# A change to a kernel

A Trainium2 kernel in Tile for eight cores. Each change is traced through the code before it is run; then its result is given, and at the end why.

## The inputs

From the reference program:

~~~python
D_MODEL = 1024
BATCH = 1
SEQ = 2048
DEPTH = 1
CTX_LEN = 256
GRID_W = 64
D_FOURIER = 512
N_FOURIER_GROUPS = 4
FOURIER_GROUP = D_FOURIER // N_FOURIER_GROUPS
D_RET = 512
N_RET_HEADS = 4
RET_HEAD_DIM = D_RET // N_RET_HEADS
D_MIX = D_FOURIER + D_RET
IN_SPLITS = (D_FOURIER, 2 * D_FOURIER, 2 * D_FOURIER + D_RET,
             2 * D_FOURIER + 2 * D_RET, 2 * D_FOURIER + 3 * D_RET)
D_IN = 2 * D_FOURIER + 4 * D_RET
RET_CHUNK = 128
ROPE_BASE = 10000.0
QK_SCALE = RET_HEAD_DIM ** -0.5
EPS = 1e-6
kernel_name = "hymba_fnet_retnet_prefix_dit_block"
_drawn_inputs = setup_float32
def setup_float32(seed: int = 0) -> dict:
    key = jax.random.key(0)
    ks = jax.random.split(key, 16)
    n = jax.random.normal
    base_gamma = 1.0 - 2.0 ** (-5.0 - np.arange(N_RET_HEADS, dtype=np.float32))
    base_logit = jnp.asarray(np.log(base_gamma / (1.0 - base_gamma)), jnp.float32)
    return {
        "x": n(ks[0], (BATCH, SEQ, D_MODEL), jnp.float32),
        "c": n(ks[1], (BATCH, D_MODEL), jnp.float32),
        "ctx": n(ks[2], (BATCH, CTX_LEN, D_MODEL), jnp.float32),
        "c_ctx": n(ks[3], (D_MODEL,), jnp.float32),
        "w_ada": n(ks[4], (DEPTH, D_MODEL, 3 * D_MODEL), jnp.float32) * (0.5 * D_MODEL ** -0.5),
        "b_ada": n(ks[5], (DEPTH, 3 * D_MODEL), jnp.float32) * 0.01,
        "g_pre": 1.0 + 0.02 * n(ks[6], (DEPTH, D_MODEL), jnp.float32),
        "g_post": 1.0 + 0.02 * n(ks[7], (DEPTH, D_MODEL), jnp.float32),
        "w_in": n(ks[8], (DEPTH, D_MODEL, D_IN), jnp.float32) * D_MODEL ** -0.5,
        "w_fourier": n(ks[9], (DEPTH, N_FOURIER_GROUPS, FOURIER_GROUP, FOURIER_GROUP), jnp.float32) * FOURIER_GROUP ** -0.5,
        "decay_logit": base_logit[None, None, :] + 0.05 * n(ks[10], (DEPTH, 2, N_RET_HEADS), jnp.float32),
        "ret_gn_gain": 1.0 + 0.02 * n(ks[11], (DEPTH, D_RET), jnp.float32),
        "w_out": n(ks[12], (DEPTH, D_MIX, D_MODEL), jnp.float32) * D_MIX ** -0.5,
    }
def setup_float32(seed=0):
    import zlib
    import numpy as np
    out = dict(_drawn_inputs(seed))
    spreads = {}
    factors = {'b_ada': 4.183, 'g_pre': 5.489, 'g_post': 8.0, 'ret_gn_gain': 8.0}
    for name, (base, spread) in spreads.items():
        noise = np.random.default_rng([zlib.crc32(name.encode()), seed]).standard_normal(out[name].shape)
        drawn = base * np.exp(spread * noise) if base else spread * noise
        out[name] = __import__('jax').numpy.asarray(drawn.astype(out[name].dtype))
    for name, factor in factors.items():
        out[name] = (out[name] * factor).astype(out[name].dtype)
    return out
def setup_inputs():
    return {k: jnp.asarray(v).astype(jnp.bfloat16) for k, v in setup_float32(0).items()}
~~~

## The kernel

This version passes the check below.

~~~python
import contextlib
import math
import numpy as np
import ml_dtypes
from concourse import mybir, bass
from concourse.libnrt import PhysicalAddress, get_dma_mask_from_physical, logical_to_physical_core_id
BF = mybir.dt.bfloat16
F32 = mybir.dt.float32
ACT = mybir.ActivationFunctionType
ALU = mybir.AluOpType
ENG = mybir.EngineType
GROUP = [list(range(8))]
EPS = 1e-6
DEPTH = 3
def input_shard_spec():
    ax = ("core_a", "core_b", "hbm")
    return {"w_ada": (None, None, ax), "b_ada": (None, ax)}
def _chunk(r):
    return r // 2 + 8 * (r % 2)
def _consts():
    bf = ml_dtypes.bfloat16
    p = np.arange(128)
    dft = np.zeros((8, 128, 4, 2, 129), np.float32)
    phase = np.zeros((8, 128, 2, 2, 66), np.float32)
    li = np.concatenate([np.arange(0, 129, 2), np.arange(1, 128, 2)])
    for r in range(8):
        n = 128 * np.arange(4)[None, :, None] + p[:, None, None]
        l = 128 * _chunk(r) + li
        ang = np.pi * (((2 * n + 1) * l[None, None, :]) % 4096) / 2048
        dft[r, :, :, 0, :] = np.cos(ang)
        dft[r, :, :, 1, :] = np.sin(ang)
        for a, part in enumerate((l[:65], l[65:])):
            phase[r, :, 0, a, :len(part)] = np.cos(np.pi * part / 2048)
            phase[r, :, 1, a, :len(part)] = np.sin(np.pi * part / 2048)
    inv = 10000.0 ** (-np.arange(32, dtype=np.float32) / 32)
    rot = np.zeros((8, 128, 2, 2, 128), np.float32)
    for r in range(8):
        for t in range(2):
            pos = 128 * (15 - _chunk(r) if t else _chunk(r)) + p
            ar = (pos // 64)[:, None] * inv[None, :]
            ac = (pos % 64)[:, None] * inv[None, :]
            rot[r, :, t, 0, :] = np.concatenate([np.cos(ar), np.cos(ar), np.cos(ac), np.cos(ac)], 1)
            rot[r, :, t, 1, :] = np.concatenate([-np.sin(ar), np.sin(ar), -np.sin(ac), np.sin(ac)], 1)
    a128 = 2 * np.pi * ((p[:, None] * p[None, :]) % 128) / 128
    cm = np.concatenate([np.eye(128), np.cos(a128) / 512, -np.sin(a128) / 512], 1)
    d = p[None, :] - p[:, None]
    cols = np.stack([127 - p, p, 255 - p, p, 127 - p, 128 + p], 1)
    cd = np.concatenate([np.maximum(d, 0), np.maximum(-d, 0),
                         np.broadcast_to(p + 1, (128, 128)), np.broadcast_to(128 - p, (128, 128))], 1)
    dp = np.concatenate([dft.reshape(8, 128, 1032), phase.reshape(8, 128, 264)], 2)
    return dp.astype(bf), rot.reshape(8, 128, 512).astype(bf), np.concatenate([cm, cols], 1).astype(bf), cd.astype(bf)
def kernel(tc, ins, outs):
    nc = tc.nc
    x, ctx = ins["x"][0], ins["ctx"][0]
    w_ada, b_ada = ins["w_ada"][0], ins["b_ada"][0]
    w_in, w_out = ins["w_in"][0], ins["w_out"][0]
    out = outs[0][0]
    dft_np, rot_np, cm_np, cd_np = _consts()
    cd_d = nc.inline_tensor(cd_np, name="cd_tab")
    dft_d = nc.inline_tensor(dft_np, name="dft_tab")
    rot_d = nc.inline_tensor(rot_np, name="rot_tab")
    cm_d = nc.inline_tensor(cm_np, name="cm_tab")
    with tc.sbuf_pool(name="sb", bufs=1) as sb, tc.sbuf_pool(name="wk", bufs=2) as wk, \
            tc.psum_pool(name="ps", bufs=1) as ps, \
            tc.manual_schedule(engines={ENG.PE, ENG.Activation, ENG.DVE, ENG.Pool, ENG.SP}):
        def pa(name, shape=(128, 512), dt=F32):
            return ps.tile(list(shape), dt, name=name, tag="a", bufs=6)
        def pt(name, shape, dt=BF):
            return ps.tile(list(shape), dt, name=name, tag="t", bufs=2)
        cs = sb.tile([128, 8, 2], BF, name="cs")
        cst = sb.tile([128, 2, 8], BF, name="cst")
        wa = sb.tile([128, 8, 384], BF, name="wa", tag="s1")
        cm = sb.tile([128, 262], BF, name="cm")
        cd = sb.tile([128, 512], BF, name="cd")
        vrow = sb.tile([32, 128], BF, name="vrow")
        dl = sb.tile([128, 2, 4], BF, name="dl")
        xt = sb.tile([128, 2, 1024], BF, name="xt")
        ct = sb.tile([128, 1, 1024], BF, name="ct", tag="ct")
        wpair = [sb.tile([128, 2, 8, 512], BF, name="w%d" % i, tag="w%d" % i) for i in range(3)]
        W_V, W_K, W_F, W_Q, W_FG, W_RG = (wpair[0][:, 0], wpair[0][:, 1], wpair[1][:, 0], wpair[1][:, 1],
                                          wpair[2][:, 0], wpair[2][:, 1])
        wo = sb.tile([128, 8, 1024], BF, name="wo")
        wc = sb.tile([128, 8, 256], BF, name="wc", tag="wcz")
        dftp = sb.tile([128, 1296], BF, name="dftp")
        dft = dftp[:, 0:1032].rearrange("p (a b c) -> p a b c", a=4, b=2)
        phase = dftp[:, 1032:1296].rearrange("p (s a l) -> p s a l", s=2, a=2)
        rot = sb.tile([128, 2, 2, 128], BF, name="rot")
        wf = sb.tile([128, 4, 128], BF, name="wf")
        eps = sb.tile([128, 1], F32, name="eps")
        lnsc = sb.tile([128, 1], F32, name="lnsc")
        warm = sb.tile([128, 1], F32, name="warm")
        adall = sb.tile([128, 8, 6], F32, name="adall")
        rb1 = sb.tile([128, 8, 2, 128], BF, name="rb1")
        rb2 = sb.tile([128, 8, 2, 128], BF, name="rb2")
        fe = sb.tile([128, 8, 4, 256], BF, name="fe")
        hTp = sb.tile([128, 8, 256], BF, name="hTp")
        cin = sb.tile([128, 2, 64], F32, name="cin")
        idt = sb.tile([128, 128], BF, name="idt")
        zz = sb.tile([128, 512], BF, name="zz", tag="zz")
        mhalf = sb.tile([128, 4], F32, name="mhalf")
        stack = contextlib.ExitStack()
        nc.gpsimd.memset(vrow[:], 0.0)
        nc.vector.memset(zz[:], 0.0)
        nc.vector.memset(eps[:], EPS)
        nc.vector.memset(mhalf[:], -0.5)
        nc.vector.memset(lnsc[:], -0.5 * math.log(128.0))
        apid = nc.scalar.partition_id()
        row0 = apid // 2 * 128 + (apid % 2) * 1024
        nc.scalar.dma_start(out=xt[:, 0, :], in_=x[bass.ds(row0, 128), :])
        nc.gpsimd.dma_start(out=vrow[20:23, :], in_=b_ada.rearrange("(a f) -> a f", f=128))
        nc.gpsimd.dma_start(out=vrow[0:8, :], in_=ins["g_pre"][0].rearrange("(a f) -> a f", f=128))
        nc.gpsimd.dma_start(out=vrow[8:16, :], in_=ins["g_post"][0].rearrange("(a f) -> a f", f=128))
        nc.gpsimd.dma_start(out=dl[:].rearrange("p a b -> p (a b)"), in_=ins["decay_logit"][0].rearrange("a b -> (a b)").partition_broadcast(128))
        nc.gpsimd.dma_start(out=vrow[24:28, :], in_=ins["ret_gn_gain"][0].rearrange("(a f) -> a f", f=128))
        sb1 = sb.tile([128, 8, 2, 128], BF, name="sb1", tag="sbx")
        nc.scalar.activation(warm[:], eps[:], ACT.Exp)
        ccx = stack.enter_context(tc.collective(replica_groups=GROUP, shared_outs=[adall[:], rb1[:], fe[:], rb2[:], hTp[:], cin[:]], sems=6))
        inflight = []
        def load(o, i, after=None):
            dma = nc.sync.dma_start(out=o, in_=i)
            deps = []
            if len(inflight) >= DEPTH + 6:
                deps.append(inflight[-DEPTH].ins.name)
            if after is not None:
                deps.append(after.ins.name)
            for d in deps:
                tc.add_manual_dep(dma.ins, d, mybir.DependencyInfo(mybir.DependencyClass.Sync, mybir.DependencyReason.DATA))
            inflight.append(dma)
        wav = w_ada.rearrange("(p j) n -> p j n", p=128)
        load(wa[:, 0:4], wav[:, 0:4])
        nc.sync.dma_start(out=cst[:, 0, :], in_=ins["c"][0].rearrange("(p j) -> p j", p=128))
        nc.sync.dma_start(out=cst[:, 1, :], in_=ins["c_ctx"].rearrange("(p j) -> p j", p=128))
        load(idt[:], cm_d[:, 0:128])
        load(wa[:, 4:8], wav[:, 4:8])
        pid = nc.sync.partition_id()
        nc.sync.dma_start(out=xt[:, 1, :], in_=x[bass.ds(1920 - (pid // 2 * 128 + (pid % 2) * 1024), 128), :])
        win = w_in.rearrange("(k p) n -> p k n", p=128)
        def load_w(o, col, after=None, halves=(0, 1)):
            for h in halves:
                load(o[:, 4 * h:4 * h + 4], win[:, 4 * h:4 * h + 4, col:col + 512], after if h == halves[0] else None)
        load(W_V[:, 0:2], win[:, 0:2, 2048:2560])
        load(W_V[:, 2:4], win[:, 2:4, 2048:2560])
        def loads_a(ada_done):
            load_w(W_V, 2048, ada_done, halves=(1,))
            load(cm[:], cm_d[:, 128:390])
            load_w(W_K, 1536)
            load(wf[:], ins["w_fourier"][0].rearrange("g c d -> c g d"))
            load(ct[:, 0, :], ctx[bass.ds((pid % 2) * 128, 128), :])
            nc.sync.dma_start(out=rot[:].rearrange("p a b c -> p (a b c)"), in_=rot_d[bass.ds(pid, 1)][0])
            nc.sync.dma_start(out=cd[:], in_=cd_d[:, :])
            load(W_F[:, :, 0:256], win[:, :, bass.ds((pid % 2) * 256, 256)])
            load_w(W_Q, 1024)
            load_w(W_FG, 512, halves=(0,))
        def loads_b(sb1_done, fsd_done, f_done):
            load(dftp[:], dft_d[bass.ds(pid, 1)][0], sb1_done)
            load_w(W_FG, 512, fsd_done, halves=(1,))
            load_w(W_RG, 2560, f_done, halves=(0,))
        def loads_c(scan_done):
            load_w(W_RG, 2560, scan_done, halves=(1,))
            wov = w_out.rearrange("(k p) n -> p k n", p=128)
            for h in range(4):
                load(wo[:, 2 * h:2 * h + 2], wov[:, 2 * h:2 * h + 2])
        def filler(n):
            fl = pa("fl")
            for _ in range(n):
                nc.tensor.matmul(fl[:], zz[:, 0:128], zz[:], start=True, stop=True)
        ident = idt[:]
        def row_stats(src, name):
            ss = sb.tile([128, 1], F32, name=name + "ss")
            j0 = wk.tile([128, 1024], BF, name="j0", tag="junk", bufs=1)
            for t in range(1):
                nc.scalar.activation(j0[:], src[:, t, :], ACT.Square, scale=1.0 / 32, accum_out=ss[:, t:t + 1])
            return ss
        def row_rstd(ss):
            nc.gpsimd.tensor_scalar(ss[:], ss[:], EPS, None, ALU.add)
            nc.gpsimd.tensor_tensor(ss[:], ss[:], mhalf[:, 0:1], ALU.pow)
        def normalize(src, ss, name):
            xn = sb.tile([128, 1, 1024], BF, name=name + "xn", tag="xn")
            nc.vector.tensor_scalar(xn[:, 0, :], src[:, 0, :], ss[:], None, ALU.mult)
            return xn
        def normalize_early(src, name):
            xn = sb.tile([128, 2, 1024], BF, name=name + "xn", tag="xn")
            j0 = wk.tile([128, 1024], BF, name="j0", tag="junk", bufs=1)
            j1 = wk.tile([128, 1024], BF, name="j1", tag="junk2", bufs=1)
            ss = [sb.tile([128, 3], F32, name=name + "ss%d" % t) for t in range(2)]
            def stats(t):
                nc.scalar.activation(j0[:, 0:512], src[:, t, 0:512], ACT.Square, scale=1.0 / 32, accum_out=ss[t][:, 0:1])
                nc.vector.scalar_tensor_tensor(j1[:, 0:512], src[:, t, 512:1024], 1.0 / 1024, src[:, t, 512:1024], ALU.mult, ALU.mult,
                                               accum_out=ss[t][:, 1:2])
            def rstd(t):
                nc.gpsimd.tensor_scalar(ss[t][:, 2:3], ss[t][:, 0:1], EPS, ss[t][:, 1:2], ALU.add, ALU.add)
                nc.gpsimd.tensor_tensor(ss[t][:, 2:3], ss[t][:, 2:3], mhalf[:, 0:1], ALU.pow)
            def scale(t):
                nc.vector.tensor_scalar(xn[:, t, :], src[:, t, :], ss[t][:, 2:3], None, ALU.mult)
            return xn, stats, rstd, scale
        def flip(xn, t, alloc):
            tps = [alloc("tp", (128, 4, 128), BF) for q in range(2)]
            for k in range(8):
                nc.tensor.transpose(tps[k % 2][:, k // 2, :], xn[:, t, 128 * k:128 * k + 128], ident)
            return tps
        def modulate(tps, which, dst, both, ks=range(8)):
            for k in ks:
                tp = tps[k % 2][:, k // 2, :]
                if k % 2 == 0 or not both:
                    nc.vector.tensor_scalar(dst[:, k], tp, smul[:, k, which:which + 1], sadd[:, k, which:which + 1],
                                            ALU.mult, ALU.add)
                else:
                    nc.scalar.activation(dst[:, k], tp, ACT.Identity, bias=sadd[:, k, which:which + 1],
                                         scale=smul[:, k, which:which + 1])
        abps = []
        def channel_tables():
            for i in range(2):
                abps.append(pa("abp"))
                nc.tensor.matmul(abps[i][:], cm[:, 128 * i:128 + 128 * i], wf[:].rearrange("p g d -> p (g d)"), start=True, stop=True)
        filler(8)
        lg = sb.tile([128, 2, 4], F32, name="lg")
        lt = sb.tile([128, 2, 4], F32, name="lt")
        kd = sb.tile([128, 2, 4], F32, name="kd")
        csf = sb.tile([128, 2, 8], F32, name="csf")
        nc.scalar.activation(csf[:], cst[:], ACT.Exp, scale=-1.0)
        nc.vector.tensor_scalar(csf[:], csf[:], 1.0, None, ALU.add)
        nc.vector.reciprocal(csf[:], csf[:])
        nc.vector.tensor_tensor(cs[:].rearrange("p j c -> p c j"), csf[:], cst[:], ALU.mult)
        vc = sb.tile([128, 32], F32, name="vc")
        xn, x_stats, x_rstd, x_scale = normalize_early(xt, "x")
        x_stats(0)
        x_rstd(0)
        ada_ps = pa("ada_ps", (128, 3, 2))
        for j in range(8):
            if j == 4:
                filler(3)
                vps = pa("vps", (128, 32), BF)
                nc.tensor.transpose(vps[:], vrow[:], ident[0:32, 0:32])
                nc.vector.tensor_copy(vc[:], vps[:])
            for b in range(3):
                am = nc.tensor.matmul(ada_ps[:, b, :], wa[:, j, 128 * b:128 * b + 128], cs[:, j, :], start=j == 0 and b == 0, stop=j == 7,
                                 skip_group_check=True)
        x_scale(0)
        ada = sb.tile([128, 3, 2], F32, name="ada")
        ada_done = nc.vector.tensor_tensor(ada[:], ada_ps[:], vc[:, 20:23].unsqueeze(2).to_broadcast([128, 3, 2]), ALU.add)
        loads_a(ada_done)
        x_stats(1)
        filler(2)
        tps0 = flip(xn, 0, pt)
        inc = ccx.remote_dma_broadcast_einops(adall[:], ada[:].rearrange("p a b -> p (a b)"), remote_sem=ccx.sems[0],
                                              repeat="R p f -> S p R f")
        x_rstd(1)
        ccx.wait_inc(ccx.sems[0], inc, acquire=[adall[:]])
        gpid = nc.gpsimd.partition_id()
        ghd = gpid // 2
        av = adall[:].rearrange("p r (b c) -> p (r b) c", c=2)
        smul = sb.tile([128, 8, 2], F32, name="smul")
        sadd = sb.tile([128, 8, 2], F32, name="sadd")
        nc.vector.scalar_tensor_tensor(smul[:], av[:, 8:16, :], 1.0, vc[:, 0:8].unsqueeze(2).to_broadcast([128, 8, 2]),
                                       ALU.add, ALU.mult)
        nc.vector.tensor_copy(sadd[:], av[:, 0:8, :])
        gcol = sb.tile([128, 8], BF, name="gcol")
        nc.vector.tensor_tensor(gcol[:], av[:, 16:24, 0], vc[:, 8:16], ALU.mult)
        gts = [pa("gt") for i in range(2)]
        for k in range(8):
            nc.tensor.matmul(gts[k // 4][:, 128 * (k % 4):128 * (k % 4) + 128], gcol[:, k:k + 1].to_broadcast([128, 128]), ident,
                             start=True, stop=True)
        hT = sb.tile([128, 8, 256], BF, name="hT")
        modulate(tps0, 0, hT[:, :, 0:128], True, range(4))
        x_scale(1)
        modulate(tps0, 0, hT[:, :, 0:128], True, range(4, 8))
        vps = [pa("vp") for t in range(2)]
        def project_v(t, ks):
            for k in ks:
                nc.tensor.matmul(vps[t][:], hT[:, k, 128 * t:128 * t + 128], W_V[:, k, :], start=k == 0, stop=k == 7)
        project_v(0, range(2))
        tps1 = flip(xn, 1, pa)
        modulate(tps1, 0, hT[:, :, 128:256], True)
        gtab = sb.tile([128, 1024], BF, name="gtab")
        for i in range(2):
            nc.scalar.copy(gtab[:, 512 * i:512 * i + 512], gts[i][:])
        nc.vector.tensor_scalar(lg[:], dl[:], 0.0, None, ALU.min)
        nc.vector.tensor_scalar(lt[:], dl[:], 0.0, None, ALU.max)
        nc.vector.tensor_tensor(lt[:], lg[:], lt[:], ALU.subtract)
        nc.scalar.activation(lt[:], lt[:], ACT.Exp)
        nc.scalar.activation(lt[:], lt[:], ACT.Ln, bias=1.0)
        nc.vector.tensor_tensor(lg[:], lg[:], lt[:], ALU.subtract)
        nc.vector.tensor_tensor(kd[:], lg[:], cm[:, 256:258].unsqueeze(2).to_broadcast([128, 2, 4]), ALU.mult)
        kdb = sb.tile([128, 2, 4], BF, name="kdb")
        nc.scalar.activation(kdb[:], kd[:], ACT.Exp)
        hTr = sb.tile([128, 8, 128], BF, name="hTr")
        nc.vector.tensor_copy(hTr[:], hT[:, :, 128:256][:, :, ::-1])
        own = sb.tile([128, 2], F32, name="own")
        nc.gpsimd.tensor_copy(own[:].unsqueeze(2), lg[:, :, bass.ds(ghd, 1)])
        kdc = sb.tile([128, 2], F32, name="kdc")
        nc.gpsimd.tensor_tensor(kdc[:], cm[:, bass.ds(258 + 2 * (gpid % 2), 2)], own[:], ALU.mult)
        def to_partner(dst, src, sem):
            ns = set()
            for arm in tc.SwitchCoreId([ENG.Pool]):
                r = arm.logical % 8
                peer = logical_to_physical_core_id(arm.logical - r + (r ^ 1), arm.node_id_4, trn_type="TRN2")
                pp = PhysicalAddress.from_phys(peer)
                mask = get_dma_mask_from_physical(arm.pa.phys, peer)
                ns.add((bin(mask).count("1"), bin(get_dma_mask_from_physical(peer, arm.pa.phys)).count("1")))
                ccx.remote_dma(dst, src(r), remote_sem=sem, pid=pp.pnc, routing_id=pp.rid, dma_engine_mask=mask)
            assert len(ns) == 1 and len(set(list(ns)[0])) == 1, ns
            return list(ns)[0][0]
        def project(w, t, name, src=None):
            pp = pa(name)
            for k in range(8):
                nc.tensor.matmul(pp[:], hTr[:, k, :] if src is hTr else hT[:, k, 128 * t:128 * t + 128], w[:, k, :], start=k == 0, stop=k == 7)
            return pp
        vb = sb.tile([128, 2, 512], BF, name="vb")
        vs = sb.tile([128, 2, 4, 2, 2, 64], BF, name="vs", tag="vs")
        project_v(0, range(2, 4))
        project_v(1, range(4))
        project_v(0, range(4, 8))
        project_v(1, range(4, 8))
        for t in range(2):
            nc.scalar.copy(vb[:, t, :], vps[t][:])
            for d in range(2):
                nc.vector.tensor_tensor(vs[:, t, :, :, d, :], vb[:, t, :].rearrange("p (h e c) -> p h e c", h=4, e=2),
                                        kdb[:, d, :].unsqueeze(2).unsqueeze(3).to_broadcast([128, 4, 2, 64]), ALU.mult)
        rots = {}
        def rotary(w, t, r, eng, early=False):
            qp = project(w, t, "qp")
            qb = wk.tile([128, 512], BF, name="qb", tag="qb")
            nc.scalar.copy(qb[:], qp[:])
            rots[t] = qb, r, eng
            if not early:
                rotary_rest(t)
        def rotary_rest(t, steps=(0, 1)):
            qb, r, eng = rots[t][:3]
            if 0 in steps:
                t1 = wk.tile([128, 512], BF, name="t1", tag="t1")
                t2 = wk.tile([128, 512], BF, name="t2", tag="t2")
                rots[t] += (t1, t2)
                eng.tensor_tensor(t1[:].rearrange("p (h d) -> p h d", h=4), qb[:].rearrange("p (h d) -> p h d", h=4),
                                  rot[:, t, 0, :].unsqueeze(1).to_broadcast([128, 4, 128]), ALU.mult)
                tv = t2[:].rearrange("p (h a s i) -> p h a s i", h=4, a=2, s=2)
                qv = qb[:].rearrange("p (h a s i) -> p h a s i", h=4, a=2, s=2)
                sv = rot[:, t, 1, :].rearrange("p (a s i) -> p a s i", a=2, s=2)
                for s in range(2):
                    eng.tensor_tensor(tv[:, :, :, s, :], qv[:, :, :, 1 - s, :],
                                      sv[:, :, s, :].unsqueeze(1).to_broadcast([128, 4, 2, 32]), ALU.mult)
            if 1 in steps:
                t1, t2 = rots[t][3:]
                eng.tensor_tensor(r[:, t, :], t1[:], t2[:], ALU.add)
        nc.gpsimd.tensor_copy(wc[:, :, 128:256], W_V[:, :, bass.ds(ghd * 128, 128)])
        nc.gpsimd.tensor_copy(wc[:, :, 0:128], W_K[:, :, bass.ds(ghd * 128, 128)])
        hinc = to_partner(hTp[:], lambda r: hT[:], ccx.sems[4])
        ccx.wait_inc(ccx.sems[4], hinc, acquire=[hTp[:]])
        kr = sb.tile([128, 2, 512], BF, name="kr", tag="kr")
        nc.scalar.activation(kdc[:], kdc[:], ACT.Exp)
        gam = sb.tile([128, 2], F32, name="gam")
        nc.scalar.activation(gam[:], own[:], ACT.Exp, scale=128.0)
        rotary(W_K, 0, kr, nc.vector)
        channel_tables()
        ab = sb.tile([128, 3, 4, 128], BF, name="ab")
        for i in range(2):
            nc.scalar.copy(ab[:, i].rearrange("p g d -> p (g d)"), abps[i][:])
        css = row_stats(ct, "c")
        row_rstd(css)
        cn = normalize(ct, css, "c")
        marg = sb.tile([128, 3, 4, 128], F32, name="marg", tag="s2")
        mtmp = sb.tile([128, 4, 128], F32, name="mtmp", tag="mt")
        def bh(col):
            return cd[:, col:col + 128].unsqueeze(1).to_broadcast([128, 4, 128])
        def lb(d):
            return lg[:, d, :].unsqueeze(2).to_broadcast([128, 4, 128])
        nc.gpsimd.tensor_tensor(marg[:, 0], bh(0), lb(0), ALU.mult)
        nc.gpsimd.tensor_tensor(mtmp[:], bh(128), lb(1), ALU.mult)
        nc.gpsimd.tensor_tensor(marg[:, 0], marg[:, 0], mtmp[:], ALU.add)
        nc.gpsimd.tensor_tensor(marg[:, 1], bh(256), lb(0), ALU.mult)
        nc.gpsimd.tensor_tensor(marg[:, 2], bh(384), lb(1), ALU.mult)
        nc.gpsimd.tensor_scalar(ab[:, 2], ab[:, 1], -1.0, None, ALU.mult)
        rotary(W_K, 1, kr, nc.vector)
        fo = wk.tile([128, 2, 256], F32, name="fo", tag="junk2", bufs=1)
        fsd = sb.tile([128, 2, 2, 256], F32, name="fsd", tag="xn")
        f = sb.tile([128, 4, 256], BF, name="f")
        def project_f(w):
            pp = pa("fp", (128, 256))
            for k in range(8):
                nc.tensor.matmul(pp[:], w[:, k, :], W_F[:, k, 0:256], start=k == 0, stop=k == 7)
            return pp
        fp = [project_f(w) for w in (hT[:, :, 0:128], hTr)]
        for i in range(2):
            nc.scalar.copy(fo[:, i], fp[i][:])
        hTpr = sb.tile([128, 8, 128], BF, name="hTpr", tag="ct")
        nc.vector.tensor_copy(hTpr[:], hTp[:, :, 128:256][:, :, ::-1])
        ctps = flip(cn, 0, pt)
        hcT = sb.tile([128, 8, 128], BF, name="hcT", tag="hk")
        modulate(ctps, 1, hcT, False)
        for t in range(2):
            for hp in range(2):
                sp = pa("sp", (128, 2, 256))
                for i in range(2):
                    h = 2 * hp + i
                    nc.tensor.matmul(sp[:, i, :], kr[:, t, 128 * h:128 * h + 128],
                                     vs[:, t, h].rearrange("p a b c -> p (a b c)"), start=True, stop=True)
                dst = sb1[:, 4 * hp:4 * hp + 4, t, :]
                srcv = sp[:].rearrange("p i (e c) -> p (i e) c", e=2)
                sb1_done = nc.scalar.copy(dst, srcv)
        inc = ccx.remote_dma_broadcast_einops(rb1[:].rearrange("p r a b -> p r (a b)"), sb1[:].rearrange("p r a b -> p r (a b)"),
                                              remote_sem=ccx.sems[1], rearrange="R p S f -> S p R f")
        fp = [project_f(hTp[:, :, 0:128])]
        cp = pa("cp", (128, 256))
        for k in range(8):
            nc.tensor.matmul(cp[:], hcT[:, k, :], wc[:, k, :], start=k == 0, stop=k == 7)
        kvc = sb.tile([128, 3, 128], BF, name="kvc")
        nc.scalar.copy(kvc[:, 0, :], cp[:, 0:128])
        nc.vector.tensor_tensor(kvc[:, 1:3, :], cp[:, 128:256].unsqueeze(1).to_broadcast([128, 2, 128]),
                                kdc[:].unsqueeze(2).to_broadcast([128, 2, 128]), ALU.mult)
        fp.append(project_f(hTpr))
        stp = pa("stp", (128, 2, 128))
        nc.tensor.matmul(stp[:].rearrange("p d e -> p (d e)"), kvc[:, 0, :], kvc[:, 1:3, :].rearrange("p d e -> p (d e)"),
                         start=True, stop=True)
        cst2 = sb.tile([128, 2, 2, 64], F32, name="cst2", tag="zz")
        nc.scalar.copy(cst2[:], stp[:].rearrange("p d (e c) -> p e d c", e=2))
        cinc = to_partner(cin[:], lambda r: cst2[:, 1 - r % 2], ccx.sems[5])
        cown = sb.tile([128, 2, 64], F32, name="cown")
        nc.scalar.copy(cown[:], stp[:, :, bass.ds((apid % 2) * 64, 64)])
        for i in range(2):
            fd = nc.vector.tensor_tensor(fsd[:, 1, i], fo[:, i], fp[i][:], ALU.subtract)
            if i == 0:
                fsd_done = fd
            nc.vector.tensor_tensor(fsd[:, 0, i], fo[:, i], fp[i][:], ALU.add)
        for i, a in ((1, 0), (0, 0), (0, 1), (1, 1)):
            f_done = (nc.gpsimd if (i, a) == (1, 0) else nc.vector).tensor_tensor(f[:, 2 * i + a], fsd[:, i, 0], fsd[:, i, 1],
                                                                                ALU.subtract if a else ALU.add)
        inc2 = ccx.remote_dma_broadcast_einops(fe[:].rearrange("p r a b -> p r (a b)"), f[:].rearrange("p a b -> p (a b)"),
                                               remote_sem=ccx.sems[2], repeat="R p f -> S p R f")
        loads_b(sb1_done, fsd_done, f_done)
        ccx.wait_inc(ccx.sems[5], cinc, acquire=[cin[:]])
        ccx.wait_inc(ccx.sems[1], inc, acquire=[rb1[:]])
        kT = sb.tile([128, 2, 4, 128], BF, name="kT", tag="hk")
        for t in range(2):
            kp = pt("kp", (128, 4, 128))
            for h in range(4):
                nc.tensor.transpose(kp[:, h, :], kr[:, t, 128 * h:128 * h + 128], ident)
            nc.scalar.copy(kT[:, t], kp[:])
        dec = sb.tile([128, 3, 4, 128], BF, name="dec")
        nc.scalar.activation(dec[:], marg[:], ACT.Exp, bias=lnsc[:])
        qr = sb.tile([128, 2, 512], BF, name="qr")
        rotary(W_Q, 0, qr, nc.gpsimd, early=True)
        rotary(W_Q, 1, qr, nc.gpsimd, early=True)
        sb2 = sb.tile([128, 16, 2, 64], BF, name="sb2", tag="sbx")
        so = sb.tile([128, 16, 2, 64], F32, name="so", tag="s2")
        r1 = rb1[:].rearrange("p r t (d e) -> p r t d e", d=2)
        slot = [(4 * c, 4 * (7 - c) + 3, 4 * (c - 8) + 2, 4 * (15 - c) + 1)[c // 4] for c in range(16)]
        assert (slot[0], slot[15]) == (0, 1)
        nc.vector.tensor_tensor(so[:, 0:2].rearrange("p s d e -> p (s d) e")[:, 0:4:3], cown[:], cin[:], ALU.add)
        rotary_rest(0)
        rotary_rest(1, (0,))
        def scan(cs):
            for c in cs:
                for d, a, b in ((0, slot[c], slot[c + 1]), (1, slot[15 - c], slot[14 - c])):
                    nc.vector.scalar_tensor_tensor(so[:, b, d, :], so[:, a, d, :], gam[:, d:d + 1], r1[:, a // 2, a % 2, d, :],
                                                   ALU.mult, ALU.add)
        def scan_out(late):
            for odd in range(2):
                sl = slice(1, 3) if odd != late else slice(0, 4, 3)
                sv, dv = [q[:].rearrange("p (T r t) d e -> p T r (t d) e", T=4, t=2)[:, :, odd, sl] for q in (so, sb2)]
                if late:
                    last = nc.vector.tensor_copy(dv, sv)
                else:
                    last = nc.scalar.copy(dv, sv)
            return last
        sg = sb.tile([128, 8, 256], BF, name="sg", tag="vs")
        def gate(half, w, ts):
            c0, c1 = 128 * ts[0], 128 * ts[-1] + 128
            for m in range(2):
                gp = pa("gp", (128, 2, c1 - c0))
                for i in range(2):
                    c = 128 * (2 * m + i)
                    for k in range(8):
                        nc.tensor.matmul(gp[:, i, :], w[:, k, c:c + 128], hT[:, k, c0:c1], start=k == 0, stop=k == 7)
                b = 4 * half + 2 * m
                nc.scalar.activation(sg[:, b:b + 2, c0:c1], gp[:], ACT.Silu)
        gps = []
        def gate_rg0(h):
            for m in range(2):
                if h == 0:
                    gps.append(pa("gp", (128, 2, 128)))
                for i in range(2):
                    c = 128 * (2 * m + i)
                    for k in range(4 * h, 4 * h + 4):
                        nc.tensor.matmul(gps[m][:, i, :], W_RG[:, k, c:c + 128], hT[:, k, 0:128], start=k == 0 and i == 0,
                                         stop=k == 7, skip_group_check=True)
                if h == 1:
                    nc.scalar.activation(sg[:, 4 + 2 * m:6 + 2 * m, 0:128], gps[m][:], ACT.Silu)
        qT = sb.tile([128, 2, 3, 4, 128], BF, name="qT")
        def flip_q(t):
            kp = pt("kp", (128, 4, 128))
            for h in range(4):
                nc.tensor.transpose(kp[:, h, :], qr[:, t, 128 * h:128 * h + 128], ident)
            nc.scalar.copy(qT[:, t, 0], kp[:])
        def decay_q(t):
            for d in range(2):
                (nc.vector, nc.gpsimd)[t].tensor_tensor(qT[:, t, 1 + d], qT[:, t, 0], dec[:, 1 + d], ALU.mult)
        scan(range(7))
        scan_out(0)
        gate(0, W_FG, (0, 1))
        scan(range(7, 15))
        scan_done = scan_out(1)
        flip_q(0)
        inc = ccx.remote_dma_broadcast_einops(rb2[:].rearrange("p r a b -> p r (a b)"),
                                              sb2[:].rearrange("p (r t) d e -> p r (t d e)", t=2),
                                              remote_sem=ccx.sems[3], rearrange="R p S f -> S p R f")
        loads_c(scan_done)
        rotary_rest(1, (1,))
        ccx.wait_inc(ccx.sems[2], inc2, acquire=[fe[:]])
        ccx.wait_inc(ccx.sems[3], inc, acquire=[rb2[:]])
        stack.close()
        sT = sb.tile([128, 2, 4, 128], BF, name="sT", tag="kr")
        def scores(t):
            scp = pa("scp", (128, 4, 128))
            for h in range(4):
                nc.tensor.matmul(scp[:, h, :], kT[:, t, h, :], qT[:, t, 0, h, :], start=True, stop=True)
            nc.vector.tensor_tensor(sT[:, t], scp[:], dec[:, 0], ALU.mult)
        zT = sb.tile([128, 8, 256], BF, name="zT", tag="wcz")
        eos, yps_f = {}, {}
        pc = sb.tile([128, 2, 4, 2, 66], BF, name="pc")
        pcr = sb.tile([128, 2, 4, 2, 66], BF, name="pcr")
        def fourier(par, gs=range(4)):
            n, l0 = (64, 65) if par else (65, 0)
            for g in gs:
                if par == 0:
                    eos[g] = pa("eo", (128, 2, 2, 65))
                for c in range(2):
                    for T in range(4):
                        nc.tensor.matmul(eos[g][:, par, c, 0:n], fe[:, 2 * T + g // 2, 2 * par + c, 128 * (g % 2):128 * (g % 2) + 128], dft[:, T, c, l0:l0 + n],
                                         start=T == 0, stop=T == 3)
        def fourier_evac(par):
            n = 64 if par else 65
            for g in range(4):
                nc.scalar.mul(pc[:, par, g, :, 0:n], eos[g][:, par, :, 0:n], -1.0 if par and g > 1 else 1.0)
        def fourier_turn(par, gs=slice(0, 4)):
            n = 64 if par else 65
            m = gs.stop - gs.start
            ts = []
            for i in range(2):
                tt = wk.tile([128, m, 2, 66], BF, name="tt%d" % i, tag="tt%d" % i)
                nc.vector.tensor_tensor(tt[:, :, :, 0:n], pc[:, par, gs, :, 0:n],
                                        phase[:, i, par, 0:n].unsqueeze(1).unsqueeze(1).to_broadcast([128, m, 2, n]), ALU.mult)
                ts.append(tt)
            nc.vector.tensor_tensor(pcr[:, par, gs, 0, 0:n], ts[0][:, :, 0, 0:n], ts[1][:, :, 1, 0:n], ALU.add)
            nc.vector.tensor_tensor(pcr[:, par, gs, 1, 0:n], ts[0][:, :, 1, 0:n], ts[1][:, :, 0, 0:n], ALU.subtract)
        def fourier_out(t):
            fourier_mm(t)
            fourier_gate(t)
        def fourier_mm(t):
            yps_f[t] = yp = pa("yp", (128, 4, 2, 64))
            for g in range(4):
                if t == 0:
                    for c in range(2):
                        nc.tensor.matmul(yp[:, g], ab[:, c, g, :], pcr[:, :, g, c, 0:64], start=c == 0, stop=c == 1)
                else:
                    for a in range(2):
                        for c in range(2):
                            nc.tensor.matmul(yp[:, g, a, :], ab[:, 2 * c, g, :], pcr[:, a, g, c, 1 - a:65 - a], start=c == 0, stop=c == 1)
        def fourier_gate(t):
            yp = yps_f[t]
            r = slice(128 * t, 128 * t + 128)
            nc.vector.tensor_tensor(zT[:, 0:4, r].rearrange("p g (l a) -> p g a l", a=2), yp[:] if t == 0 else yp[:, :, :, ::-1],
                                    sg[:, 0:4, r].rearrange("p g (l a) -> p g a l", a=2), ALU.mult)
        ons, lns = {}, {}
        def ret_out(t):
            op = pa("op", (128, 4, 128))
            for h in range(4):
                nc.tensor.matmul(op[:, h, :], sT[:, t, h, :], vb[:, t, 128 * h:128 * h + 128], start=True, stop=False)
                for d in range(2):
                    nc.tensor.matmul(op[:, h, :].rearrange("p (a b) -> p a b", a=2), qT[:, t, 1 + d, h, :],
                                     rb2[:, 2 * h:2 * h + 2, t, 64 * d:64 * d + 64], start=False, stop=d == 1)
            ons[t] = op
        def ret_ln(t):
            ret_stats(t)
            ret_scale(t)
        def ret_stats(t):
            op = ons[t]
            st = wk.tile([128, 4, 6], F32, name="st", tag="st")
            mv = wk.tile([128, 4, 2], F32, name="mv", tag="mv")
            for h in range(4):
                nc.vector.bn_stats(st[:, h, :], op[:, h, :])
            for h in range(4):
                nc.vector.bn_aggr(mv[:, h, :], st[:, h, :])
            lns[t] = op, mv
        def ret_scale(t):
            op, mv = lns[t]
            rs = wk.tile([128, 4], F32, name="rs", tag="rs")
            if t == 0:
                nc.gpsimd.tensor_scalar(rs[:], mv[:, :, 1], EPS, None, ALU.add)
                nc.gpsimd.tensor_tensor(rs[:], rs[:], mhalf[:], ALU.pow)
            else:
                nc.scalar.activation(rs[:], mv[:, :, 1], ACT.Sqrt, bias=eps[:])
                nc.vector.reciprocal(rs[:], rs[:])
            on = wk.tile([128, 4, 128], BF, name="on", tag="on")
            nb = wk.tile([128, 4], F32, name="nb", tag="nb")
            nc.vector.scalar_tensor_tensor(nb[:], mv[:, :, 0], -1.0, rs[:], ALU.mult, ALU.mult)
            for h in range(4):
                nc.scalar.activation(on[:, h, :], op[:, h, :], ACT.Identity, bias=nb[:, h:h + 1], scale=rs[:, h:h + 1])
            ons[t] = on
        def ret_flip(t):
            otp = pt("otp", (128, 4, 128))
            for h in range(4):
                nc.tensor.transpose(otp[:, h, :], ons[t][:, h, :], ident)
            r = slice(128 * t, 128 * t + 128)
            for h in range(4):
                nc.vector.scalar_tensor_tensor(zT[:, 4 + h, r], otp[:, h, :], vc[:, 24 + h:25 + h], sg[:, 4 + h, r], ALU.mult, ALU.mult)
        decay_q(0)
        fourier(0)
        fourier_evac(0)
        scores(0)
        fourier(1)
        fourier_evac(1)
        flip_q(1)
        decay_q(1)
        fourier_turn(0)
        fourier_turn(1)
        gate_rg0(0)
        ret_out(0)
        ret_stats(0)
        scores(1)
        fourier_out(0)
        gate_rg0(1)
        ret_scale(0)
        ret_out(1)
        ret_stats(1)
        fourier_mm(1)
        o = sb.tile([128, 2, 1024], BF, name="o", tag="s1")
        oe = [sb.tile([128, 8, 1024], BF, name="oe%d" % i, tag=("w1", "oe1")[i]) for i in range(2)]
        ostack = contextlib.ExitStack()
        occ = ostack.enter_context(tc.collective(replica_groups=GROUP, shared_outs=[q[:] for q in oe], sems=28,
                                                 alternate_barrier_sems=True))
        for t in range(2):
            ms = wk.tile([128, 6], F32, name="ms", tag="ms")
            junk = wk.tile([128, 1024], BF, name="junk", tag="junk", bufs=1)
            yt = sb.tile([128, 512], F32, name="yt", tag="s2")
            yn = wk.tile([128, 512], BF, name="yn", tag="t1")
            pieces = ((0, 512), (512, 320), (832, 192))
            banks = [pa("yps") for _ in pieces]
            def part(i, ks):
                for k in ks:
                    nc.tensor.matmul(banks[i][:, 0:pieces[i][1]], zT[:, k, 128 * t:128 * t + 128],
                                     wo[:, k, pieces[i][0]:pieces[i][0] + pieces[i][1]], start=k == 0, stop=k == 7)
            for i in range(3):
                part(i, range(4))
                if t == 0 and i == 0:
                    nc.scalar.activation(warm[:], eps[:], ACT.Sqrt)
                    ret_flip(0)
                    ret_scale(1)
                    fourier_gate(1)
            for i, (c0, n) in enumerate(pieces):
                yps = banks[i]
                if t == 0 and i == 0:
                    for j in range(3):
                        part(j, (4, 5))
                part(i, (6, 7) if t == 0 else range(4, 8))
                nc.scalar.activation(junk[:, c0:c0 + n], yps[:, 0:n], ACT.Square, scale=1.0 / 32, accum_out=ms[:, i:i + 1])
                if i == 0:
                    nc.vector.tensor_tensor(yt[:, 0:512], yps[:], gtab[:, 0:512], ALU.mult)
                elif i == 1:
                    nc.vector.scalar_tensor_tensor(ms[:, 3:4], ms[:, 0:1], EPS, ms[:, 1:2], ALU.add, ALU.add)
                else:
                    nc.scalar.activation(ms[:, 4:5], ms[:, 2:3], ACT.Sqrt, bias=ms[:, 3:4])
            nc.vector.reciprocal(ms[:, 5:6], ms[:, 4:5])
            for i, (c0, n) in list(enumerate(pieces))[1:]:
                nc.scalar.mul(yn[:, c0 - 512:c0 - 512 + n], banks[i][:, 0:n], ms[:, 5:6])
            nc.vector.scalar_tensor_tensor(o[:, t, 0:512], yt[:, 0:512], ms[:, 5:6], xt[:, t, 0:512], ALU.mult, ALU.add)
            nc.vector.tensor_tensor(yn[:], yn[:], gtab[:, 512:1024], ALU.mult)
            nc.vector.tensor_tensor(o[:, t, 512:1024], yn[:], xt[:, t, 512:1024], ALU.add)
            if t == 0:
                gate(1, W_RG, (1,))
                nc.scalar.activation(warm[:], eps[:], ACT.Sqrt)
                ret_flip(1)
            for arm in tc.SwitchCoreId([ENG.Pool, ENG.SP]):
                r = arm.logical % 8
                def core(q):
                    return logical_to_physical_core_id(arm.logical - r + q, arm.node_id_4, trn_type="TRN2")
                def store(q, u, e, src, eng=nc.sync):
                    row = 128 * (15 - _chunk(q) if u else _chunk(q))
                    eng.dma_start(out=out[row:row + 128, 512 * e:512 * e + 512], in_=src[:, 512 * e:512 * e + 512])
                pa0 = PhysicalAddress.from_phys(core(0))
                if r > 0:
                    for e in range(2):
                        c = slice(512 * e, 512 * e + 512)
                        occ.remote_dma(oe[t][:, r, c], o[:, t, c], remote_sem=occ.sems[14 * t + 7 * e + r - 1], pid=pa0.pnc,
                                       routing_id=pa0.rid, dma_engine_mask=get_dma_mask_from_physical(arm.pa.phys, core(0)))
                elif t == 0:
                    occ.wait_entry_barrier(synchronizes=[q[:] for q in oe])
                    for e in range(2):
                        store(0, 0, e, o[:, 0, :])
                else:
                    for u in range(2):
                        if u == 1:
                            for e in range(2):
                                store(0, 1, e, o[:, 1, :])
                        for e in range(2):
                            for q in (4, 6, 5, 7, 2, 1, 3):
                                n = bin(get_dma_mask_from_physical(core(q), core(0))).count("1")
                                occ.wait_inc(occ.sems[14 * u + 7 * e + q - 1], n, acquire=[oe[u][:, q, 512 * e:512 * e + 512]])
                                store(q, u, e, oe[u][:, q, :], nc.gpsimd if q < 4 else nc.sync)
        ostack.close()
~~~

## The check

Each version is built for the chip and then run in the instruction-level simulator with its race detector on. The run must end, and the outputs must be finite and agree with the reference within bounds. A version can fail by a data race, a semaphore race, a deadlock, NaN or inf, wrong values, a read of memory that it has not written, or a refusal by the build. The simulator fills memory that was never written with NaN and refuses most reads of bytes that still belong to an earlier tile. Tile gives a tile its slot at its first write; tiles of one tag take their slots in the order in which the code first writes them, while other ready work may be reordered; a deadlock over slots is found when the kernel is built.

## Change 1, to the kernel above

~~~diff
--- before.py
+++ after.py
@@ -107,10 +107,10 @@
         apid = nc.scalar.partition_id()
         row0 = apid // 2 * 128 + (apid % 2) * 1024
         nc.scalar.dma_start(out=xt[:, 0, :], in_=x[bass.ds(row0, 128), :])
+        nc.gpsimd.dma_start(out=dl[:].rearrange("p a b -> p (a b)"), in_=ins["decay_logit"][0].rearrange("a b -> (a b)").partition_broadcast(128))
         nc.gpsimd.dma_start(out=vrow[20:23, :], in_=b_ada.rearrange("(a f) -> a f", f=128))
         nc.gpsimd.dma_start(out=vrow[0:8, :], in_=ins["g_pre"][0].rearrange("(a f) -> a f", f=128))
         nc.gpsimd.dma_start(out=vrow[8:16, :], in_=ins["g_post"][0].rearrange("(a f) -> a f", f=128))
-        nc.gpsimd.dma_start(out=dl[:].rearrange("p a b -> p (a b)"), in_=ins["decay_logit"][0].rearrange("a b -> (a b)").partition_broadcast(128))
         nc.gpsimd.dma_start(out=vrow[24:28, :], in_=ins["ret_gn_gain"][0].rearrange("(a f) -> a f", f=128))
         sb1 = sb.tile([128, 8, 2, 128], BF, name="sb1", tag="sbx")
         nc.scalar.activation(warm[:], eps[:], ACT.Exp)
@@ -138,13 +138,13 @@
         def load_w(o, col, after=None, halves=(0, 1)):
             for h in halves:
                 load(o[:, 4 * h:4 * h + 4], win[:, 4 * h:4 * h + 4, col:col + 512], after if h == halves[0] else None)
+        load(cm[:], cm_d[:, 128:390])
+        load(wf[:], ins["w_fourier"][0].rearrange("g c d -> c g d"))
         load(W_V[:, 0:2], win[:, 0:2, 2048:2560])
-        load(W_V[:, 2:4], win[:, 2:4, 2048:2560])
         def loads_a(ada_done):
-            load_w(W_V, 2048, ada_done, halves=(1,))
-            load(cm[:], cm_d[:, 128:390])
+            load(W_V[:, 2:4], win[:, 2:4, 2048:2560], ada_done)
+            load_w(W_V, 2048, halves=(1,))
             load_w(W_K, 1536)
-            load(wf[:], ins["w_fourier"][0].rearrange("g c d -> c g d"))
             load(ct[:, 0, :], ctx[bass.ds((pid % 2) * 128, 128), :])
             nc.sync.dma_start(out=rot[:].rearrange("p a b c -> p (a b c)"), in_=rot_d[bass.ds(pid, 1)][0])
             nc.sync.dma_start(out=cd[:], in_=cd_d[:, :])
@@ -223,8 +223,15 @@
         nc.vector.tensor_tensor(cs[:].rearrange("p j c -> p c j"), csf[:], cst[:], ALU.mult)
         vc = sb.tile([128, 32], F32, name="vc")
         xn, x_stats, x_rstd, x_scale = normalize_early(xt, "x")
+        nc.vector.tensor_scalar(lg[:], dl[:], 0.0, None, ALU.min)
+        nc.vector.tensor_scalar(lt[:], dl[:], 0.0, None, ALU.max)
+        nc.vector.tensor_tensor(lt[:], lg[:], lt[:], ALU.subtract)
+        nc.scalar.activation(lt[:], lt[:], ACT.Exp)
+        nc.scalar.activation(lt[:], lt[:], ACT.Ln, bias=1.0)
         x_stats(0)
         x_rstd(0)
+        nc.vector.tensor_tensor(lg[:], lg[:], lt[:], ALU.subtract)
+        nc.scalar.activation(warm[:], eps[:], ACT.Exp)
         ada_ps = pa("ada_ps", (128, 3, 2))
         for j in range(8):
             if j == 4:
@@ -242,6 +249,7 @@
         x_stats(1)
         filler(2)
         tps0 = flip(xn, 0, pt)
+        channel_tables()
         inc = ccx.remote_dma_broadcast_einops(adall[:], ada[:].rearrange("p a b -> p (a b)"), remote_sem=ccx.sems[0],
                                               repeat="R p f -> S p R f")
         x_rstd(1)
@@ -274,12 +282,9 @@
         gtab = sb.tile([128, 1024], BF, name="gtab")
         for i in range(2):
             nc.scalar.copy(gtab[:, 512 * i:512 * i + 512], gts[i][:])
-        nc.vector.tensor_scalar(lg[:], dl[:], 0.0, None, ALU.min)
-        nc.vector.tensor_scalar(lt[:], dl[:], 0.0, None, ALU.max)
-        nc.vector.tensor_tensor(lt[:], lg[:], lt[:], ALU.subtract)
-        nc.scalar.activation(lt[:], lt[:], ACT.Exp)
-        nc.scalar.activation(lt[:], lt[:], ACT.Ln, bias=1.0)
-        nc.vector.tensor_tensor(lg[:], lg[:], lt[:], ALU.subtract)
+        ab = sb.tile([128, 3, 4, 128], BF, name="ab")
+        for i in range(2):
+            nc.scalar.copy(ab[:, i].rearrange("p g d -> p (g d)"), abps[i][:])
         nc.vector.tensor_tensor(kd[:], lg[:], cm[:, 256:258].unsqueeze(2).to_broadcast([128, 2, 4]), ALU.mult)
         kdb = sb.tile([128, 2, 4], BF, name="kdb")
         nc.scalar.activation(kdb[:], kd[:], ACT.Exp)
@@ -350,10 +355,6 @@
         gam = sb.tile([128, 2], F32, name="gam")
         nc.scalar.activation(gam[:], own[:], ACT.Exp, scale=128.0)
         rotary(W_K, 0, kr, nc.vector)
-        channel_tables()
-        ab = sb.tile([128, 3, 4, 128], BF, name="ab")
-        for i in range(2):
-            nc.scalar.copy(ab[:, i].rearrange("p g d -> p (g d)"), abps[i][:])
         css = row_stats(ct, "c")
         row_rstd(css)
         cn = normalize(ct, css, "c")
~~~

### Trace

1. Hunks in order.
 - Hunk 1: the `dl` DMA goes first on the Pool queue.
 - Hunk 2: the `cm` and `wf` loads move ahead of `W_V`, and `W_V[:, 2:4]` moves into `loads_a` with the `ada_done` dependency.
 - Hunk 3: the `lg`/`lt` chain moves before the `ada_ps` matmuls, and a second `warm` Exp is added.
 - Hunk 4: `channel_tables()` moves directly after `flip(xn, 0, pt)`. It takes two PSUM tiles `abp` of tag "a" (bufs=6).
 - Hunk 5: the old `lg`/`lt` chain is removed. `ab` and its two ACT copies now sit after the `gtab` copies.
 - Hunk 6: the old `channel_tables()` and `ab` copies are removed.

2. Hunk 1. The destinations `dl` and `vrow` are disjoint. `vrow` is zeroed by `nc.gpsimd.memset(vrow[:], 0.0)` beforehand, and Tile orders each DMA after it. This closes.

3. Hunk 2. Is every byte of `W_V` still loaded? Rows 0:2 come before `loads_a`, 2:4 first inside it, and 4:8 by `load_w(W_V, 2048, halves=(1,))`. All eight are covered. Could a manual dependency form a cycle? Calls before `loads_a` are wa, idt, wa, cm, wf, W_V: six. Inside it W_V 2:4 is the seventh, W_V 4:8 the eighth, W_K the ninth and tenth. The tenth sees length 9 and depends on `inflight[-3]`, the seventh, an earlier load. That one waits on `ada_done`, which needs `wa`, `cst`, `vrow` and `idt`, all issued earlier. No cycle arises here.

4. Hunk 3. `lg` and `lt` are allocated before the chain, and `dl` is filled by the moved DMA. DVE writes `lg` and `lt`, ACT applies Exp and Ln, DVE subtracts. The added `warm` activation reads `eps`, set by memset, and writes an otherwise unused scratch. The next readers of `lg` (`kd`, `own`, `marg`) come later under the same name. ScalarE and VectorE both accept these SBUF operands. Values are unchanged.

5. Hunks 4 and 6, operands. `channel_tables` reads `cm[:, 0:256]` and `wf`, both loaded before `loads_a`. `ab[:, 2]` is still derived later on Pool from `ab[:, 1]`. Each `abp` is 512 fp32, one 2 KiB bank, as the Trainium skill's PSUM page limits a matmul output.

6. Hunks 4 and 5, slots of tag "a". First writes, in code order: fl, ada_ps, fl, vps, fl, abp0, abp1, gt0, gt1, vp0, tp0, tp1, vp1. The first five release without trouble: fillers have no reader, `ada_ps` is read by `ada_done`, and the transposed `vps` by `nc.vector.tensor_copy(vc[:], vps[:])`. Those five precede the remote exchange, so all six slots can become free.
 Then abp0, abp1, gt0, gt1, vp0 (by `project_v(0, range(2))`) and tp0 (by k=0 of `flip(xn, 1, pa)`) fill six. tp1, written at k=1, is the seventh.

7. Can any of those six be released before tp1 is written?
 - abp0 and abp1: read only by `nc.scalar.copy(ab[:, i]...)`, after the `gtab` copies on ACT.
 - gt0 and gt1: read by `nc.scalar.copy(gtab[:, 512 * i:512 * i + 512], gts[i][:])`, written after `modulate(tps1, 0, hT[:, :, 128:256], True)`.
 - vp0: finished only by `project_v(0, range(4, 8))`, later on PE, and then read by `vb`.
 - tp0: read at k=0,2,4,6 by DVE; k=2 on PE stands behind k=1.
 ACT's next instructions are the odd k of that `modulate`, the first reading tp1. So PE waits for a slot, the slot waits for ACT's copies, and those stand behind an ACT read of tp1.

8. Is the order on ACT fixed? `tc.manual_schedule(engines={ENG.PE, ENG.Activation, ...})` names all five engines, which indicates written order on each. If ready work could pass the stalled `modulate`, the `gtab` copies would free gt0. The printed lines give no such exception for ACT. As a check on the count, the version before the change held gt0, gt1, vp0, tp0, tp1, vp1 here: exactly six. The two `abp` tiles, formerly allocated after these were drained, are what exceeds it.

9. Remaining place: the `pt` tag. tps0 takes both slots and is drained by `modulate(tps0, ...)` before `ctps`; unchanged.

10. Loads, values and first reads hold up. The fault met first is the cyclic wait over tag "a": seven live tiles in six slots, with the releasing copies behind the consumer of the seventh. The build's slot assignment should find it on every schedule that keeps written order. The residual doubt is whether ACT copies may be hoisted. The forecast is a deadlock.

Verdict before the run: it deadlocks (chance of passing: 7 in 100).

### Result

The version deadlocked.

~~~text
concourse.bass_interp.DeadlockException: Deadlock detected!
Tile tp_299 (needed by I-301, InstMatmult from kernel.py::199) is waiting for a slot of tag 'a' of pool 'ps' (bufs=6); all of that tag's slots are held by abp_258, abp_260, gt_274, gt_275, tp_298, vp_294.
If the tiles on a line above must be live at the same time, raise bufs= for their tag or give some of them another tag.
Core 0, ins I-302, InstMatmult from kernel.py::199 deadlocked waiting for instruction I-301, InstMatmult from kernel.py::199 to start in instruction I-302
Core 0, ins I-303, InstMatmult from kernel.py::199 deadlocked waiting for instruction I-302, InstMatmult from kernel.py::199 to start in instruction I-303
Core 0, ins I-306, InstMatmult from kernel.py::199 deadlocked waiting for instruction I-304, InstMatmult from kernels/tile_own_4
~~~

## Trying a fix

Steps 6 and 7 found this: tp_299, wanted by I-301, is the seventh tag "a" tile; abp_258, abp_260, gt_274, gt_275, vp_294 and tp_298 hold six. The `ab` copies must precede the odd-k `modulate(tps1, ...)` on ACT; beside `channel_tables()` they free both `abp` slots.

~~~diff
--- before.py
+++ after.py
@@ -251,4 +251,7 @@
         tps0 = flip(xn, 0, pt)
         channel_tables()
+        ab = sb.tile([128, 3, 4, 128], BF, name="ab")
+        for i in range(2):
+            nc.scalar.copy(ab[:, i].rearrange("p g d -> p (g d)"), abps[i][:])
         inc = ccx.remote_dma_broadcast_einops(adall[:], ada[:].rearrange("p a b -> p (a b)"), remote_sem=ccx.sems[0],
                                               repeat="R p f -> S p R f")
@@ -283,7 +286,4 @@
         for i in range(2):
             nc.scalar.copy(gtab[:, 512 * i:512 * i + 512], gts[i][:])
-        ab = sb.tile([128, 3, 4, 128], BF, name="ab")
-        for i in range(2):
-            nc.scalar.copy(ab[:, i].rearrange("p g d -> p (g d)"), abps[i][:])
         nc.vector.tensor_tensor(kd[:], lg[:], cm[:, 256:258].unsqueeze(2).to_broadcast([128, 2, 4]), ALU.mult)
         kdb = sb.tile([128, 2, 4], BF, name="kdb")
~~~

The two copies need only the table matmuls, which need `cm`, `wf` and earlier slots, so tp1 and vp1 take the freed `abp` slots. Live tiles are then gt0, gt1, vp0, tp0, tp1 and vp1: exactly six, as before the change. SBUF totals and values stay the same. The remaining risk is a second fault in the moved loads or the `lg` chain that the deadlock hid; both traced clean, so a pass is likely. Chance of passing: 91 in 100.

The patched version passed the check.

The run confirms that moving both `ab` copies cures the fault for the check; the patched version was not run on a chip. "The `ab` copies must precede" says too much: one `abp` or `gt` slot freed before that `modulate` lets `tp1` start, and `vp1` can take one freed after `modulate(tps1, ...)`. The change keeps its early tables. Given up: ACT's share of `modulate(tps0, ...)` now stands behind the table matmuls and both copies.

## Why change 1 failed

The deciding rule has two parts. A tile takes its slot at its first write, as the check states of Tile; it keeps the slot while an access to it is outstanding, which agrees with the holders that the message lists. In the original kernel `channel_tables()` stood after `rotary(W_K, 0, kr, nc.vector)`, when the tiles of the second flip had been drained.

On a chip. The build stops while the instructions are being ordered, so no program exists and nothing reaches a chip.

The trace in hindsight. Steps 6 and 7 decided it, with the list of first writes and the search for a tile releasable before `tp1`. The recount of step 3 also holds: the tenth load sees nine entries and depends on the seventh. Step 8 left open whether ACT copies could be hoisted past the stalled `modulate`; the message, with `abp` and `gt` tiles still holding slots, settles that they were not. The patched version passed, so no second fault was hidden behind this one.

To carry over. When a block that first writes tiles of a shared tag is moved earlier, recount the tiles of that tag live at each later first write. Where the tile that wants a slot would exceed `bufs`, check that the last access of at least one holder can finish without waiting, through data or through the order on an engine, for that tile.
